# A change to a kernel

A Trainium2 kernel in Tile. Each change is traced through the code before it is run; then its result is given, and at the end why.

## The inputs

From the reference program:

~~~python
D_MODEL = 1024
BATCH = 1
SEQ = 512
DEPTH = 1
HEAD_DIM = 64
D_ATTN = D_MODEL // 2
D_RWKV = D_MODEL - D_ATTN
D_MIX = D_ATTN + D_RWKV
N_ATTN_HEADS = D_ATTN // HEAD_DIM
N_RWKV_HEADS = D_RWKV // HEAD_DIM
DILATED_BRANCHES = ((128, 1), (512, 4), (2048, 16))
Q_BLOCK = 128
LORA_DECAY = 32
LORA_AAA = 32
LORA_MV = 32
LORA_GATE = 96
D_FF = 4 * D_MODEL
NORM_EPS = 1e-6
GN_EPS = 64e-5
N_SHIFT = 3 * D_RWKV + LORA_DECAY + LORA_AAA + LORA_GATE
N_COLS_FIRST = 3 * D_ATTN + N_SHIFT
N_COLS_REST = N_COLS_FIRST + LORA_MV
N_ATTN_HEADS_2 = 8
ATTN_WIDTH = N_ATTN_HEADS_2 * HEAD_DIM
POOL_WIDTH = D_MODEL - ATTN_WIDTH
POOL_WINDOWS = (2, 4, 8, 16)
N_POOL_GROUPS = len(POOL_WINDOWS)
POOL_GROUP = POOL_WIDTH // N_POOL_GROUPS
IN_WIDTH = 3 * ATTN_WIDTH + POOL_WIDTH
MOBA_BLOCK = 256
MOBA_TOPK = 3
QUERY_CHUNK = 32
D_FF_2 = 4 * D_MODEL
EPS = 1e-6
_drawn_inputs = setup_inputs
def setup_inputs(seed=0):
    out = dict(first_inputs(seed))
    for name, value in second_inputs(seed + 1).items():
        if name != "x":
            out[name + "_2"] = value
    return out
def setup_inputs(seed=0):
    import zlib
    import numpy as np
    out = dict(_drawn_inputs(seed))
    spreads = {}
    factors = {'decay_up': 4.921,
     'aaa_a0': 3.62,
     'gn_w': 3.133,
     'gn_b': 8.0,
     'norm_mix_2': 7.107,
     'pool_scale_2': 21.851,
     'norm_mlp_2': 19.055,
     'norm_final_2': 7.401}
    for name, (base, spread) in spreads.items():
        noise = np.random.default_rng([zlib.crc32(name.encode()), seed]).standard_normal(out[name].shape)
        drawn = base * np.exp(spread * noise) if base else spread * noise
        out[name] = __import__('jax').numpy.asarray(drawn.astype(out[name].dtype))
    for name, factor in factors.items():
        out[name] = (out[name] * factor).astype(out[name].dtype)
    return out
~~~

## The kernel

This version passes the check below. Parts that the changes do not touch are left out, as marked.

~~~python
import math
from contextlib import ExitStack
import concourse.bass as bass
import concourse.tile as tile
from concourse import mybir
from concourse._compat import with_exitstack
from concourse.masks import make_identity
F32 = mybir.dt.float32
F32R = mybir.dt.float32r
BF = mybir.dt.bfloat16
I32 = mybir.dt.int32
AF = mybir.ActivationFunctionType
OP = mybir.AluOpType
AX = mybir.AxisListType
S, D, DA, DFF = 512, 1024, 512, 4096
NT = S // 128
KD = D // 128
H, HD = 8, 64
C = 64
NCH = S // C
DECAY = math.exp(-0.5)
BIG = 1.0e30
@with_exitstack
def kernel_body(
    ctx, tc, x, norm_mix_pre, norm_mix_post, norm_ffn_pre, norm_ffn_post, w_in_first, mu_shift,
    attn_out_gain, decay_w0, decay_up, aaa_a0, aaa_up, gate_up, k_k, k_a, r_k, gn_w, gn_b, w_out,
    w_ffn_up, w_ffn_down, norm_mix_2, w_in_2, w_pool_2, pool_scale_2, w_out_2, norm_mlp_2, w_up_2,
    w_down_2, norm_final_2, out, dbg=None,
):
    nc = tc.nc
    const = ctx.enter_context(tc.tile_pool(name="const", bufs=1))
    sb = ctx.enter_context(tc.tile_pool(name="sb", bufs=1))
    ps = ctx.enter_context(tc.tile_pool(name="ps", bufs=8, space=bass.MemoryType.PSUM))
    ctx.enter_context(tc.manual_schedule())
    def b8(shape, dt, name):
        return sb.tile(shape, dt, tag="b8", bufs=16, name=name)
    def t2(shape, name, dt=F32):
        return sb.tile(shape, dt, tag="t2", bufs=16, name=name)
    def t4(shape, name):
        return sb.tile(shape, F32, tag="t4", bufs=2, name=name)
    def small(w, name):
        return sb.tile([128, w], F32, tag="small", bufs=10, name=name)
    def tiny(name):
        return sb.tile([128, 2], F32, tag="tiny", bufs=16, name=name)
    def pt(shape, name):
        return ps.tile(shape, F32, tag="p", name=name)
    def dump(name, ap):
        if dbg is not None and name in dbg:
            nc.sync.dma_start(dbg[name], ap)
    clock = {"PE": 0.0, "V": 0.0, "A": 0.0, "G": 0.0, "D": 0.0}
    there = {}
    def at(x, eng=None):
        if isinstance(x, (tuple, list)):
            return max((at(y, eng) for y in x), default=0.0)
        if not isinstance(x, bass.AP):
            return 0.0
        t, by = there.get(x.tensor.name, (0.0, eng))
        return t + (0.06 if by == eng else 0.2)
    def ran(eng, dst, reads, cost, after=0.0):
        t = max(clock[eng], at(reads, eng), clock["PE"] - 1.0 if eng != "PE" else 0.0)
        clock[eng] = t + cost
        for d in dst:
            there[d.tensor.name] = t + cost + after, eng
    def lead(eng, t):
        return max(0.0, clock[eng] - t - clock["PE"])
    class Engine:
        RATE = {"V": (0.07, 960), "A": (0.09, 1200), "G": (0.06, 460)}
        def __init__(self, eng, real):
            self.eng, self.real = eng, real
        def __getattr__(self, name):
            f = getattr(self.real, name)
            def call(*args, **kw):
                aps = [x for x in list(args) + list(kw.values()) if isinstance(x, bass.AP)]
                dst = [kw.get("out", aps[0])] + ([kw["accum_out"]] if "accum_out" in kw else [])
                n = math.prod(aps[0].shape[1:])
                fixed, rate = self.RATE[self.eng]
                if name in ("memset", "tensor_copy", "tensor_scalar", "iota"):
                    rate *= 2
                ran(self.eng, dst, aps[1:], fixed + n / rate)
                return f(*args, **kw)
            return call
    V, A, G = Engine("V", nc.vector), Engine("A", nc.scalar), Engine("G", nc.gpsimd)
    def dma(dst, src):
        ran("D", [dst], [src], math.prod(dst.shape) / 9e4, 2.0)
        nc.sync.dma_start(dst, src)
    queue, side = [], []
    owed = [0.0]
    def bg(*gens):
        queue.append([[g, 0.0] for g in gens])
    def fork(gen):
        if not queue:
            queue.append([])
        queue[0].append([gen, 0.0])
    def step(task, group):
        try:
            x = next(task[0])
            task[1] = 0.0 if x is None else clock["PE"] + x if isinstance(x, (int, float)) else at(x)
        except StopIteration:
            group.remove(task)
    def pull(n=1, other=0.0):
        while queue and not queue[0]:
            queue.pop(0)
        some = False
        if queue:
            for task in list(queue[0]):
                if n > 0 and task[1] <= clock["PE"]:
                    step(task, queue[0])
                    some = True
                    n -= 1
        owed[0] += other
        while owed[0] >= 1.0:
            owed[0] -= 1.0
            some = beside() or some
        return some
    def beside():
        if side and side[0][1] <= clock["PE"]:
            step(side[0], side)
            return True
        return False
    def alone(other=1.0):
        if not pull(2, other):
            t = [task[1] for task in (queue[0] if queue else []) + side[:1]]
            clock["PE"] = max(clock["PE"] + 0.05, min(t, default=0.0))
    def drain():
        while queue:
            alone(0.0)
    def mm(o, a, b, **kw):
        m, n = math.prod(a.shape[1:]), math.prod(b.shape[1:])
        cost = max(n, 128) / 2400 if a.dtype == F32R else max(0.022, (4 if a.shape[0] > 64 else 2) * n / 2400)
        ran("PE", [o], [a, b], cost)
        nc.tensor.matmul(o, a, b, **kw)
    def tr(o, a):
        ran("PE", [o], [a], 0.107)
        nc.tensor.transpose(o, a, ident)
    RAW, WB = 3, 2
# ... lines 136 to 138 left out
    def w_load():
        j = done["load"]
        if j < len(plan):
            src, shape = plan[j]
            r = sb.tile(shape, F32, tag="raw", bufs=RAW, name="raw")
            dma(r, src)
            raws[j] = r
            done["load"] += 1
    def w_split():
        j = done["split"]
        if j < len(plan):
            shape = plan[j][1]
            h = sb.tile(shape, F32R, tag="wh", bufs=WB, name="wh")
            l = sb.tile(shape, F32R, tag="wl", bufs=WB, name="wl")
            r = raws.pop(j)
            A.copy(h, r)
            splitter[done["split"] % len(splitter)].tensor_tensor(l, r, h.bitcast(F32), op=OP.subtract)
            parts[j] = (h, l)
            done["split"] += 1
            w_load()
    def w_next():
        i = done["use"]
        while done["split"] < min(len(plan), i + WB):
            w_split()
        done["use"] += 1
        return parts.pop(i)
    def p_cols(w, c0, n=128):
        plan.append((w[:, c0:c0 + n].rearrange("(k p) c -> p k c", p=128), [128, 8, n]))
    def p_rows(w, r0, nr, c0, n):
        plan.append((w[r0:r0 + nr, c0:c0 + n].rearrange("(k p) c -> p k c", p=128), [128, nr // 128, n]))
    ATT_RW, RW_ATT = (0, 1, 2, 3, 4, 5, 6, 7), (4, 5, 6, 7, 0, 1, 2, 3)
    NA = 4
    w1, w2 = w_in_first, w_in_2[0]
    rw_cols = [3072, 3104] + [1536 + i * 512 + ft * 128 for ft in range(4) for i in (1, 0)]
    rw_cols += [2560 + ft * 128 for ft in range(4)]
    for c0 in rw_cols[:NA] + rw_cols:
        p_cols(w1, c0)
    def plan_qkv(w):
        for g in range(4):
            p_rows(w, g * 256, 256, 1024, 512)
        for ft in range(4):
            p_cols(w, ft * 128)
            p_cols(w, 512 + ft * 128)
    plan_qkv(w1)
    def plan_out(w, *orders):
        for ks in orders:
            for k in ks:
                p_rows(w, k * 128, 128, 0, 1024)
    def plan_ffn(wu, wd):
        for half in range(2):
            if half == 0:
                for r in range(2):
                    for m in range(NA):
                        p_cols(wu, m * 128)
            for m in range(NA if half == 0 else 0, 16):
                p_cols(wu, half * 2048 + m * 128)
            for c in range(2):
                for r in range(2 if half and c else 1):
                    for g in range(8):
                        p_rows(wd, half * 2048 + g * 256, 256, c * 512, 512)
# ... lines 199 to 209 left out
    plan_ffn(w_up_2[0], w_down_2[0])
    def mm3(o, lh, ll, rh, rl, first, last, rate=1, other=0.0):
        mm(o, lh, rh, start=first, stop=False)
        pull(rate, other)
        mm(o, lh, rl, start=False, stop=False)
        pull(rate, other)
        mm(o, ll, rh, start=False, stop=last)
        pull(rate, other)
    class Mixed:
        def __init__(self):
            self.p, self.ready = {}, set()
        def alloc(self, q, r):
            self.p[q, r] = b8([128, 2, 4, 256], F32R, "mix")
        def sl(self, q, t, part):
            return self.p[q, t // 2][:, part, :, (t % 2) * 128:(t % 2) * 128 + 128]
        def hi(self, k, a, b):
            return self.sl(k // 4, a // 128, 0)[:, k % 4]
        def lo(self, k, a, b):
            return self.sl(k // 4, a // 128, 1)[:, k % 4]
    class Pair:
        def __init__(self, n, name):
            self.h, self.l = [], []
            for _ in range(n // 4):
                self.h.append(b8([128, 4, 512], F32R, name + "h"))
                self.l.append(b8([128, 4, 512], F32R, name + "l"))
        def sl(self, q, t, part):
            return (self.l if part else self.h)[q][:, :, t * 128:(t + 1) * 128]
        def hi(self, k, a=0, b=512):
            return self.h[k // 4][:, k % 4, a:b]
        def lo(self, k, a=0, b=512):
            return self.l[k // 4][:, k % 4, a:b]
    def rstd_of(ss, w, n, eps):
        v = small(w, "var")
        V.tensor_scalar(v, ss, 1.0 / n, eps, op0=OP.mult, op1=OP.add)
        r = small(w, "rstd")
        G.tensor_tensor(r, v, mhalf[:, :w], op=OP.pow)
        return r
    def transpose_to(src, pair, q, t):
        p = pt([128, 4, 128], "tp")
        for k in range(4):
            tr(p[:, k, :], src[k] if isinstance(src, list) else src[:, k * 128:(k + 1) * 128])
        yield p
        ho, lo = pair.sl(q, t, 0), pair.sl(q, t, 1)
        A.copy(ho, p)
        V.tensor_tensor(lo, p, ho.bitcast(F32), op=OP.subtract)
        yield
    def norm_T(src, gain, pair, t):
        h = t4([128, D], "hn")
        j = t2([128, D], "junk", BF)
        ss = small(1, "ss")
        A.activation(j, src, AF.Square, accum_out=ss)
# ... lines 261 to 267 left out
        for q in range(2):
            yield from transpose_to(h[:, q * 512:(q + 1) * 512], pair, q, t)
    def bcast(src, dst):
        dma(dst, src.partition_broadcast(128))
        return dst
    def two_gains(a, b):
        g = b8([128, 2, D], F32, "gains")
        bcast(a, g[:, 0])
        bcast(b, g[:, 1])
        return [[g[:, i, c * 512:c * 512 + 512] for c in range(2)] for i in range(2)]
    def gain_of(a):
        g = [t2([128, 512], "gain") for _ in range(2)]
        for c in range(2):
            bcast(a[c * 512:c * 512 + 512], g[c])
        return g
    hp = Pair(8, "h")
    xres = [b8([128, 2, 1024], F32, "xres") for _ in range(2)]
    xx = [xres[t // 2][:, t % 2] for t in range(NT)]
    def load_x(t):
        dma(xx[t], x[0, t * 128:(t + 1) * 128, :])
    grow = t4([1, D], "grow")
    dma(grow, norm_mix_pre[0:1])
    load_x(0)
    load_x(1)
# ... lines 292 to 296 left out
    for r, src in ((PW0, decay_w0), (PA0, aaa_a0), (PKK, k_k), (PKA, k_a), (PPS, pool_scale_2)):
        dma(prow[r:r + 4], src[0].rearrange("(a b) -> a b", b=128))
    dma(prow[PRK:PRK + 4], r_k[0].rearrange("(a c) b -> a (c b)", c=2))
    dma(prow[PMU:PMU + 12], mu_shift[0, 0:1536].rearrange("(a b) -> a b", b=128))
    dma(prow[PML:PML + 1], mu_shift[0:1, 1536:1664])
    dma(prow[PML + 1:PML + 2], mu_shift[0:1, 1568:1696])
    mhalf = const.tile([128, 8], F32, name="mhalf")
    G.memset(mhalf, -0.5)
    ones = t2([1, 128], "ones")
    G.memset(ones, 1.0)
    g1 = b8([128, D], F32, "g1")
    for c in range(2):
        p = pt([128, 512], "gain")
        mm(p, ones, grow[:, c * 512:c * 512 + 512], start=True, stop=True)
        V.tensor_copy(g1[:, c * 512:c * 512 + 512], p)
    ident = const.tile([128, 128], F32, name="ident")
    make_identity(nc, ident)
    prm = const.tile([128, NPR], F32, name="prm")
    omu = const.tile([128, 14], F32, name="omu")
    masko = const.tile([128, 128], F32, name="masko")
    ind2 = const.tile([128, 2], F32, name="ind2")
    m1 = const.tile([128, 512], F32, name="m1")
    def col(i):
        return prm[:, i:i + 1]
    def delta_to(d):
        G.iota(d, pattern=[[-1, 512]], base=384, channel_multiplier=1, allow_small_or_imprecise_dtypes=True)
    def constants():
        p = pt([128, 128], "pp")
        nc.tensor.transpose(p[:, :NPR], prow, ident[:NPR, :NPR])
        V.tensor_copy(prm, p[:, :NPR])
        V.tensor_scalar(omu, prm[:, PMU:PMU + 14], -1.0, 1.0, op0=OP.mult, op1=OP.add)
        yield
        G.memset(masko, 1.0)
        for hf in range(2):
            rows = masko[hf * 64:hf * 64 + 64]
            G.affine_select(out=rows[:, 0:64], in_=rows[:, 0:64], pattern=[[1, 64]],
                            compare_op=OP.is_gt, fill=0.0, base=0, channel_multiplier=-1)
            G.affine_select(out=rows[:, 64:128], in_=rows[:, 64:128], pattern=[[1, 64]],
                            compare_op=OP.is_ge, fill=0.0, base=0, channel_multiplier=-1)
        G.memset(ind2, 0.0)
        for par in range(2):
            G.memset(ind2[par * 64:par * 64 + 64, par:par + 1], 1.0)
        yield
        work = b8([128, 4, 512], F32, "count")
        delta, di, cnt, tmp = (work[:, i] for i in range(4))
        di, dm = di.bitcast(I32), tmp.bitcast(I32)
        delta_to(delta)
        V.tensor_copy(di, delta)
        yield work
        V.tensor_scalar(cnt, delta, 128.0, None, op0=OP.is_le)
        yield work
        for d in (4, 16):
            V.tensor_single_scalar(dm, di, d - 1, op=OP.bitwise_and)
            yield work
            V.tensor_copy(tmp, dm)
            yield work
            V.scalar_tensor_tensor(cnt, tmp, 0.0, cnt, op0=OP.is_equal, op1=OP.add)
            yield work
        V.tensor_scalar(m1, cnt, 0.0, BIG, op0=OP.is_equal, op1=OP.mult)
        yield work
        for n in (2, 3):
            V.tensor_scalar(tmp, cnt, float(n), -math.log(n), op0=OP.is_equal, op1=OP.mult)
            yield work
            V.tensor_add(m1, m1, tmp)
            yield work
        V.tensor_scalar(tmp, delta, 0.0, BIG, op0=OP.is_lt, op1=OP.mult)
        yield work
        V.tensor_add(m1, m1, tmp)
        yield work
    def proj_feat(pair, a=0, b=512, rate=1, other=0.0, p=None):
        wh, wl = w_next()
        p = pt([128, 512], "pj") if p is None else p
        for k in range(KD):
            mm3(p[:, a:b], wh[:, k], wl[:, k], pair.hi(k, a, b), pair.lo(k, a, b), k == 0, k == KD - 1,
                rate, other / 3)
        return p
    def proj_tok(pair, rate=1):
        pv = [pt([128, 512], "pv") for _ in range(NT)]
        for g in range(4):
            wh, wl = w_next()
            for kk in range(2):
                k = 2 * g + kk
                for t in range(NT):
                    a, b_ = t * 128, (t + 1) * 128
                    mm3(pv[t], pair.hi(k, a, b_), pair.lo(k, a, b_), wh[:, kk], wl[:, kk], k == 0, k == KD - 1,
                        rate)
        dst = b8([128, 4, 512], F32, "vt")
        for t in range(NT):
            (V.tensor_copy if t % 2 else A.copy)(dst[:, t, :], pv[t])
        return dst
    def proj_halves(pair, n, rate=1):
        ps_ = [pt([128, 512], "pj") for _ in range(n)]
        splitter[:] = [V]
        for a, b in ((0, 256), (256, 512)):
            for p in ps_:
                proj_feat(pair, a, b, rate, p=p)
            if a == 0:
                drain()
        splitter[:] = [V]
        return ps_
    def proj_qk(pair, ft, rate=1, other=0.0):
        q, k = t2([128, 512], "q"), t2([128, 512], "k")
        A.activation(q, proj_feat(pair, rate=rate, other=other), AF.Copy, scale=-0.125)
        A.copy(k, proj_feat(pair, rate=rate, other=other))
        qk[ft] = q, k
    qk = {}
    scanm = t2([128, 512], "scanm")
    G.memset(scanm, 1.0)
    G.memset(scanm.rearrange("p (c t) -> p c t", t=C)[:, :, 0:1], 0.0)
    sxg = const.tile([128, 512], F32, name="sxg")
    bk = [b8([128, 2, 1024], F32, "bk") for _ in range(2)]
    xr = [b8([128, 2, 8, 2, 64], F32, "xr") for _ in range(2)]
    bkt = [b8([128, 4, 4, 128], F32, "bkt") for _ in range(2)]
    pcs = const.tile([128, 4, 8], F32, name="pcs")
    bss = const.tile([128, 4, 8], F32, name="bss")
    nn = const.tile([128, 8, 4], F32, name="nn")
    def ch(ap):
        return ap.rearrange("p (c t) -> p c t", t=C)
    def shift(p, i, name):
        s = t2([128, 512], "sh")
        G.memset(s[:, 0:1], 0.0)
        A.activation(s[:, 1:512], p[:, 0:511], AF.Identity, scale=col(PMU + i))
        V.scalar_tensor_tensor(s, p, omu[:, i:i + 1], s, op0=OP.mult, op1=OP.add)
        return s
    g01 = [norm_T(xx[t], [g1[:, 0:512], g1[:, 512:1024]], hp, t) for t in range(NT)]
    for _ in range(2):
        for g in g01[:2]:
            next(g)
    splitter[:] = [G]
    w_split()
    def second_weight():
        yield hp.h[1]
        w_split()
    bg(g01[0], g01[1], second_weight())
    drain()
    splitter[:] = [V]
    bg(g01[2], g01[3])
    first = proj_halves(hp, NA)
    ups = t4([128, 2, 512], "ups")
    for g in range(4):
        dma(ups[32 * g:32 * g + 32, 0], decay_up[0])
        dma(ups[32 * g:32 * g + 32, 1], aaa_up[0])
    consts = constants()
    next(consts)
    next(consts)
    upq = sb.tile([128, 2, 512], F32R, tag="t4", bufs=2, name="upq")
    tw = shift(first.pop(0), 12, "tw")
    A.activation(tw[0:32], tw[0:32], AF.Tanh)
    ag = shift(first.pop(0), 13, "ag")
    A.activation(sxg, ag, AF.Sigmoid)
    def stacked(z):
        q = t2([128, 512], "zq", F32R)
        for r0 in (0, 64):
            A.copy(q[r0:r0 + 32], z[0:32])
            V.tensor_tensor(q[r0 + 32:r0 + 64], z[0:32], q[0:32].bitcast(F32), op=OP.subtract)
        return q
    tw, ag = stacked(tw), stacked(ag)
    A.copy(upq, ups)
    V.tensor_tensor(upq[64:128], ups[64:128], upq[64:128].bitcast(F32), op=OP.subtract)
    def lora():
        for ft in range(4):
            b = bk[ft // 2][:, ft % 2]
            yield tw, ag, upq
            p = pt([128, 512], "lw")
            mm(p, upq[:, 0, ft * 128:(ft + 1) * 128], tw, start=True, stop=True)
            yield p
            sg = t2([128, 512], "sg")
            A.activation(sg, p, AF.Sigmoid, bias=col(PW0 + ft))
            p = pt([128, 512], "la")
            mm(p, upq[:, 1, ft * 128:(ft + 1) * 128], ag, start=True, stop=True)
            yield p, sg
            V.tensor_tensor_scan(b[:, 512:1024], scanm, sg, 0.0, op0=OP.mult, op1=OP.add)
            A.activation(b[:, 0:512], p, AF.Sigmoid, bias=col(PA0 + ft))
            yield
    def turn(ft, v):
        yield v
        p = pt([128, 4, 128], "vt")
        for t in range(NT):
            tr(p[:, t, :], v[:, t * 128:(t + 1) * 128])
        yield p
        for q in range(2):
            for e in range(2):
                r0 = 64 * e
                A.copy(uv[q][r0:r0 + 64, e::2, :, ft, :],
                       p[r0:r0 + 64, 2 * q:2 * q + 2].rearrange("p t (a v) -> p t a v", a=2))
            yield
    def heads(ft, k, r):
        b = bk[ft // 2][:, ft % 2]
        xa = xr[ft // 2][:, ft % 2]
        hd = b8([128, 4, 512], F32, "hd")
        P, Pi, km, aP = (hd[:, i] for i in range(4))
        yield b
        A.activation(P, b[:, 512:1024], AF.Exp, scale=-DECAY)
        V.tensor_scalar(km, b[:, 0:512], 1.0, col(PKA + ft), op0=OP.subtract, op1=OP.mult)
        k, r = (z() if callable(z) else z for z in (k, r))
        yield k
        sq = t2([128, 512], "sq")
        A.activation(sq, k, AF.Square, scale=col(PKK + ft))
        V.scalar_tensor_tensor(km, km, 1.0, k, op0=OP.add, op1=OP.mult)
        yield
        A.activation(Pi, b[:, 512:1024], AF.Exp, scale=DECAY)
        yield hd
        G.tensor_copy(pcs[:, ft, :], ch(P)[:, :, C - 1])
        G.tensor_tensor(aP, b[:, 0:512], Pi, op=OP.mult)
        bb = b.rearrange("p (c s t) -> p c s t", s=4, t=C)
        yield hd, sq
        V.tensor_tensor(bb[:, :, 0::3], km.rearrange("p (c s t) -> p c s t", s=2, t=C),
                        Pi.rearrange("p (c s t) -> p c s t", s=2, t=C), op=OP.mult)
        sums_ = pt([128, 4, 4], "bsp")
        for t in range(NT):
            mm(sums_[:, t, 2:4], sq[:, t * 128:(t + 1) * 128], ind2, start=True, stop=True)
        yield hd
        V.scalar_tensor_tensor(b.rearrange("p (c s) -> p c s", s=256)[:, :, 64:192],
                               k.rearrange("p (c s) -> p c s", s=128), col(PKK + ft),
                               aP.rearrange("p (c s) -> p c s", s=128), op0=OP.mult, op1=OP.mult)
        yield b
        bp = t4([128, 8, 128], "bp")
        G.tensor_tensor(bp, b.rearrange("p (c s) -> p c s", s=128),
                        pcs[:, ft, :, None].to_broadcast([128, 8, 128]), op=OP.mult)
        yield
        V.scalar_tensor_tensor(xa[:, :, 0, 1:C], ch(k)[:, :, 1:C], col(PKK + ft), ch(P)[:, :, 0:C - 1],
                               op0=OP.mult, op1=OP.mult)
        V.tensor_scalar(xa[:, :, 0, 0:1], ch(k)[:, :, 0:1], col(PKK + ft), None, op0=OP.mult)
        yield r
        rk = sq
        V.scalar_tensor_tensor(rk, r, col(PRK + ft), km, op0=OP.mult, op1=OP.mult)
        yield
        G.tensor_tensor(xa[:, :, 1, :], ch(r), ch(P), op=OP.mult)
        yield rk
        for t in range(NT):
            mm(sums_[:, t, 0:2], rk[:, t * 128:(t + 1) * 128], ind2, start=True, stop=True)
        yield sums_
        V.tensor_copy(bss[:, :, 2 * ft:2 * ft + 2], sums_[:, :, 0:2])
        V.tensor_copy(nn[:, ft::4, :], sums_[:, :, 2:4].rearrange("p t a -> p a t"))
        for q in range(2):
            yield bp
            p = pt([128, 4, 128], "bt")
            for c in range(4):
                tr(p[:, c, :], bp[:, 4 * q + c, :])
            yield p
            A.copy(bkt[q][:, :, ft, :], p)
    scr_n = nc.dram_tensor("scr_n", (2, 8, 8, 32), F32, kind="Internal").ap()
    scr_g = nc.dram_tensor("scr_g", (64, 64, 64), F32, kind="Internal").ap()
    scr_t = nc.dram_tensor("scr_t", (64, 32, 32), F32, kind="Internal").ap()
    scr_q = nc.dram_tensor("scr_q", (2, 64, 32, 32), F32, kind="Internal").ap()
    bg(lora())
    for ft in range(4):
        if first:
            z = [lambda p=p, i=i: shift(p, i * 4, "kr") for p, i in zip(first, (1, 0))]
            first = []
        else:
            z = [shift(proj_feat(hp), i * 4 + ft, "kr") for i in (1, 0)]
        (fork if ft % 2 else bg)(heads(ft, *z))
        if ft == 0:
            fork(consts)
    uv = [b8([128, 4, 2, 4, 64], F32, "uv") for _ in range(2)]
    for q in range(2):
        for c in range(4):
            r0 = 64 if c % 2 == 0 else 0
            G.memset(uv[q][r0:r0 + 64, c], 0.0)
    def attention(vt, mask, finish, lag=(2, 4)):
        units = [(ft, i, a) for ft in range(4) for i in range(NT) for a in range(2)]
        sc, pT, pvs, den, mxs = {}, {}, {}, {}, {}
        def scores(u):
            ft, i, a = units[u]
            n, r0 = (i + 1) * 128, a * 64
            if a == 0:
                den[ft, i], mxs[ft, i] = tiny("den"), tiny("max")
            p = pt([128, 512], "sc")
            mm(p[:, :n], qk[ft][0][r0:r0 + 64, i * 128:i * 128 + 128], qk[ft][1][r0:r0 + 64, 0:n],
               start=True, stop=True)
            s = t2([128, 512], "s")
            V.tensor_tensor_reduce(s[:, :n], p[:, :n], mask(2 * ft + a)[:, 512 - n:], 1.0, 3.0e38,
                                   op0=OP.add, op1=OP.min, accum_out=mxs[ft, i][:, a:a + 1])
            A.activation(s[:, :n], s[:, :n], AF.Exp, bias=mxs[ft, i][:, a:a + 1], scale=-1.0,
                         accum_out=den[ft, i][:, a:a + 1])
            sc[u] = s
        def trans(u):
            ft, i, a = units[u]
            s = sc.pop(u)
            p = pt([128, 4, 128], "ptp")
            for j in range(i + 1):
                tr(p[:, j, :], s[:, j * 128:(j + 1) * 128])
            pT[u] = t2([128, 4, 128], "pT")
            (A.copy if a else V.tensor_copy)(pT[u][:, :i + 1], p[:, :i + 1])
        def values(u):
            ft, i, a = units[u]
            if a == 0:
                pvs[0] = pt([128, 2, 64], "pv")
            t, h = pT.pop(u), 2 * ft + a
            for j in range(i + 1):
                mm(pvs[0][:, a, :], t[:, j, :], vt[:, j, h * 64:h * 64 + 64], start=(j == 0), stop=(j == i))
            if a == 1:
                rden = tiny("rden")
                V.reciprocal(rden, den.pop((ft, i)))
                o = qk[ft][0][:, i * 128:(i + 1) * 128].rearrange("p (a v) -> p a v", a=2)
                V.tensor_tensor(o, pvs.pop(0), rden[:, :, None].to_broadcast([128, 2, 64]), op=OP.mult)
                return finish(i) if ft == 3 else None
        fin, wait = [], []
        def finishing():
            if fin and at(wait) <= clock["PE"]:
                wait[:] = [next(fin[0], 0)]
                if wait[0] == 0:
                    fin.pop(0)
        for u in range(len(units) + lag[1]):
            if u < len(units):
                while units[u][0] not in qk:
                    yield 0.2
                yield qk[units[u][0]]
# ... lines 606 to 610 left out
            if lag[1] <= u:
                yield pT[u - lag[1]]
                f = values(u - lag[1])
                if f is not None:
                    fin.append(f)
        while fin:
            yield wait[:]
            finishing()
    mx = Mixed()
    def fin1(i):
# ... lines 621 to 626 left out
        s1 = small(1, "s1")
        V.tensor_reduce(s1, ss, axis=AX.X, op=OP.add)
        r = rstd_of(s1, 1, 512, 1e-6)
        yield r
        for k in range(4):
            V.scalar_tensor_tensor(o[:, k], qk[k][0][:, sl], r, vecs["ag"][:, k * 128:(k + 1) * 128],
                                   op0=OP.mult, op1=OP.mult)
        of = o.rearrange("p f v -> p (f v)")
        dump("at%d" % i, of)
        yield o
        yield from turned(i, [o[:, k] for k in range(4)])
    def fin2(i):
        yield from turned(i, [qk[k][0][:, i * 128:(i + 1) * 128] for k in range(4)])
    def turned(i, src):
        if i % 2 == 0:
            mx.alloc(0, i // 2)
        yield src
        yield from transpose_to(src, mx, 0, i)
        mx.ready.add((0, i))
    om = []
    def unit(ft, par, c):
        return om[c // 2][:, (c % 2) * 8 + par * 4 + ft, :]
    def chunk_products():
        p = pt([32, 128], "n2")
        tr(p, nn.rearrange("p h t -> p (h t)"))
        n2 = t2([32, 128], "n2s")
        V.tensor_scalar(n2, p, 1e-24, None, op0=OP.max)
        for b_ in range(2):
            dma(scr_n[b_].rearrange("h (t c) s -> (h t) c s", c=2),
                n2.rearrange("p (c b s) -> p c b s", c=2, b=2)[:, :, b_])
        for c in range(NCH):
            if c % 2 == 0:
                om.append(b8([128, 16, 128], F32, "om"))
            for par in range(2):
                r0 = par * 64
                p = pt([128, 4, 128], "o")
                for ft in range(4):
                    mm(p[:, ft, :], bk[ft // 2][r0:r0 + 64, ft % 2, c * 128:(c + 1) * 128],
                       xr[ft // 2][r0:r0 + 64, ft % 2, c].rearrange("p a t -> p (a t)"), start=True, stop=True)
                u0 = (c % 2) * 8 + par * 4
                V.tensor_tensor(om[c // 2][:, u0:u0 + 4, :], p,
                                masko[:, None, :].to_broadcast([128, 4, 128]), op=OP.mult)
                yield
            rb = 64 * (1 - c % 2)
            dma(scr_g[c:64:8].rearrange("u s t -> s u t"),
                om[c // 2][rb:rb + 64, (c % 2) * 8:(c % 2) * 8 + 8, 0:64])
        dump("om", om[0])
    def inverse():
        dd = small(32, "dd")
        dma(dd, scr_n.rearrange("b h c s -> (b h c) s"))
        gin = t4([128, 32, 32], "gin")
        for b_ in range(2):
            r0 = 32 * b_
            dma(gin[64 * b_:64 * b_ + 64], scr_g[:, r0:r0 + 32, r0:r0 + 32])
        ti = t4([128, 32, 32], "ti")
        G.memset(ti, 0.0)
        yield dd, gin
        rd = small(32, "rd")
        V.reciprocal(rd, dd)
        V.tensor_copy(ti.rearrange("p a b -> p (a b)")[:, 0::33], rd)
        V.tensor_tensor(gin, gin, rd[:, None, :].to_broadcast([128, 32, 32]), op=OP.mult)
        yield gin
        for j in range(31):
            ni, ncol = 31 - j, j + 1
            o = t2([128, ni, ncol], "outer")
            V.tensor_tensor(o, gin[:, j, j + 1:, None].to_broadcast([128, ni, ncol]),
                            ti[:, j:j + 1, 0:ncol].to_broadcast([128, ni, ncol]), op=OP.mult)
            V.tensor_tensor(ti[:, j + 1:, 0:ncol], ti[:, j + 1:, 0:ncol], o, op=OP.subtract)
            yield lead("V", 1.0)
        dma(scr_t, ti[0:64])
        V.tensor_scalar(gin, ti.rearrange("p i c -> p c i"), -1.0, None, op0=OP.mult)
        dma(scr_q.rearrange("b u s t -> (b u) s t"), gin)
        yield 0.1
        th = b8([128, 32, 64], F32, "th")
        ths.append(th)
        t11 = t4([128, 32, 32], "t11")
        for e in range(2):
            r0 = 64 * (1 - e)
            dma(t11[r0:r0 + 32], scr_t[e::2].rearrange("u i c -> i u c"))
        for par in range(2):
            G.memset(th[par * 64 + 32:par * 64 + 64, :, 0:32], 0.0)
            for b_ in range(2):
                r0 = par * 64 + b_ * 32
                dma(th[r0:r0 + 32, :, b_ * 32:b_ * 32 + 32],
                                  scr_q[b_, par * 32:par * 32 + 32].rearrange("u s t -> s u t"))
        yield t11, th
        fs = t4([128, 2, 16, 32], "fs")
        for e in range(2):
            r0 = 64 * (1 - e)
            p = pt([128, 16, 32], "f")
            for ft in range(4):
                for cp in range(4):
                    for par in range(2):
                        mm(p[par * 64 + 32:par * 64 + 64, ft * 4 + cp, :],
                           unit(ft, par, 2 * cp + e)[r0:r0 + 32, 32:64],
                           t11[r0:r0 + 32, par * 16 + ft * 4 + cp, :], start=True, stop=True)
                yield
            for par in range(2):
                q0 = par * 64 + 32
                (A.copy if par else V.tensor_copy)(fs[q0:q0 + 32, e], p[q0:q0 + 32])
        yield fs
        for e in range(2):
# ... lines 729 to 736 left out
            for par in range(2):
                q0 = par * 64
                V.tensor_scalar(th[q0:q0 + 32].rearrange("p (i e) t -> p i e t", e=2)[:, :, e, 32:64],
                                p[q0:q0 + 32], -1.0, None, op0=OP.mult)
            yield
        dump("th", th)
    ths = []
    def out_pass(r, ks, rate, ready):
        ts = (2 * r, 2 * r + 1)
        pj = {t: [pt([128, 512], "po") for _ in range(2)] for t in ts}
        for k in ks:
            while not ready(k // 4, ts):
                alone()
            wh, wl = w_next()
            for t in ts:
                a, b_ = t * 128, (t + 1) * 128
                for c in range(2):
                    sl = slice(c * 512, c * 512 + 512)
                    mm3(pj[t][c], mx.hi(k, a, b_), mx.lo(k, a, b_), wh[:, 0, sl], wl[:, 0, sl],
                        k == ks[0], k == ks[-1], rate[0], rate[1] / 3)
        return pj
    bg(chunk_products())
    bg(inverse())
    for ft in range(4):
        fork(turn(ft, shift(proj_feat(hp), 8 + ft, "v")))
    splitter[:] = [G]
    vt = proj_tok(hp)
    splitter[:] = [V]
    vecs = {}
    def load_vec():
        vec = b8([128, 4, 512], F32, "vec")
        for i, (name, src) in enumerate((("ag", attn_out_gain), ("gw", gn_w), ("gb", gn_b))):
            vecs[name] = bcast(src[0], vec[:, i])
        vecs["gu"] = vec[:, 3]
        G.memset(vec[0:32, 3], 0.0)
        dma(vec[32:128, 3], gate_up[0])
    bvq = {}
    def bonus(t):
        while t > 1 and (1, t - 2) not in mx.ready:
            yield 0.3
        b = t4([128, 2, 512], "bvq")
        bv = b[:, 0].rearrange("p (f a v) -> p f a v", f=4, a=2)
        for ee in range(2):
            r0 = 64 * ee
            c = 2 * t + ee
            G.tensor_tensor(
                bv[r0:r0 + 64].rearrange("p f a v -> p a f v"), uv[c // 4][r0:r0 + 64, c % 4],
                bss[r0:r0 + 64, t].rearrange("p (f a) -> p a f", a=2)[:, :, :, None].to_broadcast([64, 2, 4, 64]),
                op=OP.mult)
            yield b
        while not vecs:
            yield 0.3
        G.tensor_tensor(b[:, 0], b[:, 0], vecs["gb"], op=OP.add)
        bvq[t] = b[:, 0], b[:, 1]
        yield
    def group_norm(t, yt):
        while t and (1, t - 1) not in mx.ready or chunk_of[0] < 4 or not vecs:
            yield 0.3
        y = yt.rearrange("p f a v -> p (f a) v")
        yf = yt.rearrange("p f a v -> p (f a v)")
        def bc(ap):
            return ap[:, :, None].to_broadcast([128, 8, 64])
        while t not in bvq:
            yield 0.3
        bvf, sq = bvq[t]
        yield yt
        mean = small(8, "mean")
        V.tensor_reduce(mean, y, axis=AX.X, op=OP.add)
        V.tensor_scalar(mean, mean, 1.0 / HD, None, op0=OP.mult)
        yield mean
        V.tensor_tensor(y, y, bc(mean), op=OP.subtract)
        yield yt
        j = sq.rearrange("p (h v) -> p h v", v=64)
        A.activation(j, y, AF.Square)
        yield j
        var = small(8, "var")
        V.tensor_reduce(var, j, axis=AX.X, op=OP.add)
        rs = rstd_of(var, 8, HD, 64e-5)
        yield rs
        V.tensor_tensor(y, y, bc(rs), op=OP.mult)
        yield yt
        V.tensor_tensor(yf, yf, vecs["gw"], op=OP.mult)
        yield yt, bvf
        V.tensor_tensor(yf, yf, bvf, op=OP.add)
        p = pt([128, 512], "gate")
        mm(p, sxg[:, t * 128:(t + 1) * 128], vecs["gu"], start=True, stop=True)
        yield yt, p
        V.tensor_tensor(yf, yf, p, op=OP.mult)
        dump("rw%d" % t, yf)
        yield yt
        if t % 2 == 0:
            mx.alloc(1, t // 2)
        yield from transpose_to(yf, mx, 1, t)
        mx.ready.add((1, t))
    gp = {}
    def rows(par):
        return slice(par * 64, par * 64 + 64)
    def keys_values(c):
        gp[c] = pt([128, 4, 64], "gp")
        for ft in range(4):
            for par in range(2):
                mm(gp[c][rows(par), ft], unit(ft, par, c)[:, 0:64], uv[c // 4][:, c % 4, par, ft, :],
                   start=(ft == 0), stop=(c == 0), skip_group_check=True)
    SR = 1.3
    chunk_of = [-1]
    def chain():
        th, st, yt = ths[0], None, None
        keys_values(0)
        for c in range(NCH):
            q, cc, e = c // 4, c % 4, c % 2
            chunk_of[0] = c
            if e == 0:
                fork(bonus(c // 2))
            bh = 64 * (1 - e)
            g = gp.pop(c)
            if c:
                yield st
# ... lines 854 to 858 left out
            gs = sb.tile([128, 4, 64], F32, tag="gs", bufs=1, name="gs")
            A.copy(gs, g)
            if c and c + 1 < NCH:
                sps = sb.tile([128, 4, 64], F32, tag="sps", bufs=1, name="sps")
# ... lines 863 to 866 left out
            for par in range(2):
                r = rows(par)
                up = pt([128, 4, 64], "up")
                for ft in range(4):
                    mm(up[bh:bh + 64, ft], th[r, ft * 8 + c, :], gs[r, ft], start=True, stop=True)
                (A.copy if par else V.tensor_copy)(uv[q][bh:bh + 64, cc, par], up[bh:bh + 64])
            yp = pt([128, 4, 64], "yp")
            if c:
# ... lines 875 to 880 left out
            if c + 1 < NCH:
# ... lines 882 to 886 left out
                st = sb.tile([128, 4, 64], F32, tag="st", bufs=2, name="st")
                if c:
                    V.tensor_tensor(st, sp, sps, op=OP.add)
                else:
                    V.tensor_copy(st, sp)
            for ft in range(4):
                for par in range(2):
                    mm(yp[rows(par), ft], unit(ft, par, c)[:, 64:128], uv[q][:, cc, par, ft, :],
                       start=(ft == 0 and c == 0), stop=True, skip_group_check=True)
            if e == 0:
                yt = t2([128, 4, 2, 64], "yt")
            for par in range(2):
                A.copy(yt[e * 64:e * 64 + 64, :, par], yp[rows(par)])
            yield
            if e == 1:
                dump("y%d" % (c // 2), yt)
                fork(group_norm(c // 2, yt))
        chunk_of[0] = NCH
    def add_normed(t, src, gain):
        ss = small(2, "ss")
        j = t2([128, D], "junk", BF)
        g = t4([128, D], "gained")
        for c in range(2):
            sl = slice(c * 512, c * 512 + 512)
            A.activation(j[:, sl], src[c], AF.Square, accum_out=ss[:, c:c + 1])
            V.tensor_tensor(g[:, sl], src[c], gain[c], op=OP.mult)
            yield
        yield from add_scaled(t, ss, g)
    def add_scaled(t, ss, g):
        yield ss
        s1 = small(1, "s1")
        V.tensor_tensor(s1, ss[:, 0:1], ss[:, 1:2], op=OP.add)
        r = rstd_of(s1, 1, D, 1e-6)
        yield r, g
        for c in range(2):
            sl = slice(c * 512, c * 512 + 512)
            V.scalar_tensor_tensor(xx[t][:, sl], g[:, sl], r, xx[t][:, sl], op0=OP.mult, op1=OP.add)
            yield
        yield xx[t]
    def in_mx(q, ts):
        return all((q, t) in mx.ready for t in ts)
    bg(chain())
    side.append([attention(vt, lambda h: m1, fin1), 0.0])
    for ft in range(4):
        proj_qk(hp, ft, 1, SR)
# ... lines 932 to 942 left out
    hp = Pair(8, "h")
    def fin_out1(t, pj):
        yield from add_normed(t, pj, gpost)
        dump("x1_%d" % t, xx[t])
        yield from norm_T(xx[t], gains["f"], hp, t)
# ... lines 948 to 950 left out
    bg(*[fin_out1(t, pj[t]) for t in pj])
    def ffn(pair, acc, first, before, early, finish, rate=1):
        def squares(jobs, f):
            for m, p in jobs:
                yield p
                r = t2([128, 512], "relu")
                A.activation(r, p, AF.Relu)
                yield r
                V.tensor_tensor(r, r, r, op=OP.mult)
                A.copy(f.hi(m), r)
                yield f.hi(m)
                V.tensor_tensor(f.lo(m), r, f.hi(m).bitcast(F32), op=OP.subtract)
# ... lines 963 to 973 left out
                def end(t, p, c, half=half):
                    o = acc[t][:, c * 512:c * 512 + 512]
                    if first and half == 0:
                        A.copy(o, p)
                    else:
                        yield p
                        V.tensor_tensor(o, p, o, op=OP.add)
                        yield o
                    if half:
                        yield from (finish if c else early)(t)
# ... lines 984 to 999 left out
    def before1():
        gains["h"] = Pair(8, "h")
    sums = {}
    def early1(t):
        sums[t] = sb.tile([128, 2], F32, tag="sums", bufs=4, name="sums")
        j = t2([128, 512], "junk", BF)
        o = acc[t][:, 0:512]
        A.activation(j, o, AF.Square, accum_out=sums[t][:, 0:1])
        yield j
        V.tensor_tensor(o, o, gains["p"][0], op=OP.mult)
        yield
    def fin_ffn1(t):
        j = t2([128, 512], "junk", BF)
        o = acc[t][:, 512:1024]
        A.activation(j, o, AF.Square, accum_out=sums[t][:, 1:2])
        yield j
        V.tensor_tensor(o, o, gains["p"][1], op=OP.mult)
        yield from add_scaled(t, sums[t], acc[t])
        dump("x2_%d" % t, xx[t])
        yield from norm_T(xx[t], gains["m"], gains["h"], t)
# ... lines 1020 to 1023 left out
    hp = gains["h"]
    qk = {}
    for ft, p in enumerate(proj_halves(hp, NA)):
# ... lines 1027 to 1031 left out
    icnt = const.tile([128, 16], F32, name="icnt")
# ... lines 1033 to 1069 left out
        V.tensor_tensor(m, m, u, op=OP.subtract)
# ... lines 1071 to 1075 left out
        A.activation(y, p, AF.Identity, scale=col(PPS + gi))
# ... lines 1077 to 1087 left out
    for ft in range(4):
        A.activation(keys[ft][0], proj_feat(hp, other=RS2), AF.Copy, scale=-0.125)
        qk[ft] = keys[ft]
    for gi in range(4):
        fork(pool(gi, proj_feat(hp, other=RS2)))
    def in_mx2(q, ts):
        return all((q, t) in mx.ready for t in (range(4) if q else ts))
    gl2, gains["e"] = two_gains(norm_mlp_2[0], norm_final_2)
    hp = Pair(8, "h")
    def fin_out2(t, pj):
        for c in range(2):
            sl = slice(c * 512, c * 512 + 512)
            V.tensor_tensor(xx[t][:, sl], pj[c], xx[t][:, sl], op=OP.add)
            yield xx[t]
        dump("x3_%d" % t, xx[t])
        yield from norm_T(xx[t], gl2, hp, t)
# ... lines 1104 to 1107 left out
    def early2(t):
        sums[t] = sb.tile([128, 2], F32, tag="sums", bufs=4, name="sums")
        j = t2([128, 512], "junk", BF)
        A.activation(j, xx[t][:, 0:512], AF.Square, accum_out=sums[t][:, 0:1])
        yield
# ... lines 1113 to 1128 left out
_INS = ['x', 'norm_mix_pre', 'norm_mix_post', 'norm_ffn_pre', 'norm_ffn_post', 'w_in_first', 'mu_shift',
# ... lines 1130 to 1132 left out
_OUTS = [((1, 512, 1024), 'float32')]
def kernel(**inputs):
# ... lines 1135 to 1141 left out
    for name in _INS:
        a = _np.ascontiguousarray(inputs[name])
        arrays[f"in_{name}_dram"] = a
        args.append(nc.dram_tensor(f"in_{name}_dram", a.shape, _mybir.dt.from_np(a.dtype), kind="ExternalInput").ap())
    for i, (shape, dtype) in enumerate(_OUTS):
        dt = _mybir.dt.from_np(_np.dtype(dtype))
        args.append(nc.dram_tensor(f"out_{i}_dram", shape, dt, kind="ExternalOutput").ap())
# ... lines 1149 to 1154 left out
~~~

## The check

Each version is built for the chip and then run in the instruction-level simulator with its race detector on. The run must end, and the outputs must be finite and agree with the reference within bounds. A version can fail by a data race, a semaphore race, a deadlock, NaN or inf, wrong values, a read of memory that it has not written, or a refusal by the build. The simulator fills memory that was never written with NaN and refuses most reads of bytes that still belong to an earlier tile. Tile gives a tile its slot at its first write; tiles of one tag take their slots in the order in which the code first writes them, while other ready work may be reordered; a deadlock over slots is found when the kernel is built. The race detector takes semaphore waits and drains, with what follows from them, as order. Queue order serves between TensorE's matmuls and transposes, except in the row-tile case below; on another engine it does not order a compute instruction's write after an earlier compute instruction's read, whatever the distance. It also counts as data races, when nothing orders them, two engines on one PSUM bank and 32-partition quadrant, reads included; two matmuls from different row tiles of one tiling mode into one bank and quadrant; and two Pool instructions in which different Q7 cores both read or both write the same 16 partitions, the cores being counted from each operand's start partition. A wait on an engine's compute instruction covers its earlier compute instructions. Most reads of SBUF or PSUM bytes last written under another tensor's name are refused, padding included.

## Change 1, to the kernel above

~~~diff
--- before.py
+++ after.py
@@ -384,7 +384,7 @@
         for t in range(NT):
             (V.tensor_copy if t % 2 else A.copy)(dst[:, t, :], pv[t])
         return dst
-    def proj_halves(pair, n, rate=1):
+    def proj_halves(pair, n, rate=1, then=None):
         ps_ = [pt([128, 512], "pj") for _ in range(n)]
         splitter[:] = [V]
         for a, b in ((0, 256), (256, 512)):
@@ -392,6 +392,8 @@
                 proj_feat(pair, a, b, rate, p=p)
             if a == 0:
                 drain()
+                if then is not None:
+                    bg(then())
         splitter[:] = [V]
         return ps_
     def proj_qk(pair, ft, rate=1, other=0.0):
@@ -431,29 +433,37 @@
     drain()
     splitter[:] = [V]
     bg(g01[2], g01[3])
-    first = proj_halves(hp, NA)
-    ups = t4([128, 2, 512], "ups")
+    def lora_up():
+        yield upr
+        A.copy(upq, upr)
+        yield upq
+        V.tensor_tensor(upq[64:128], upr[64:128], upq[64:128].bitcast(F32), op=OP.subtract)
+        yield
+    upr, upq = b8([128, 2, 512], F32, "upr"), b8([128, 2, 512], F32R, "upq")
     for g in range(4):
-        dma(ups[32 * g:32 * g + 32, 0], decay_up[0])
-        dma(ups[32 * g:32 * g + 32, 1], aaa_up[0])
+        dma(upr[32 * g:32 * g + 32, 0], decay_up[0])
+        dma(upr[32 * g:32 * g + 32, 1], aaa_up[0])
+    first = proj_halves(hp, NA, then=lora_up)
     consts = constants()
     next(consts)
     next(consts)
-    upq = sb.tile([128, 2, 512], F32R, tag="t4", bufs=2, name="upq")
-    tw = shift(first.pop(0), 12, "tw")
-    A.activation(tw[0:32], tw[0:32], AF.Tanh)
-    ag = shift(first.pop(0), 13, "ag")
-    A.activation(sxg, ag, AF.Sigmoid)
-    def stacked(z):
+    def stacked(p, i, act):
+        z = shift(p, 12 + i, "zs")
+        if act is not None:
+            yield z
+            A.activation(z[0:32], z[0:32], act)
+        yield z
         q = t2([128, 512], "zq", F32R)
         for r0 in (0, 64):
             A.copy(q[r0:r0 + 32], z[0:32])
+        yield q
+        for r0 in (0, 64):
             V.tensor_tensor(q[r0 + 32:r0 + 64], z[0:32], q[0:32].bitcast(F32), op=OP.subtract)
-        return q
-    tw, ag = stacked(tw), stacked(ag)
-    A.copy(upq, ups)
-    V.tensor_tensor(upq[64:128], ups[64:128], upq[64:128].bitcast(F32), op=OP.subtract)
-    def lora():
+        return q, z
+    ups = set()
+    def lora(pw, pa):
+        tw, _ = yield from stacked(pw, 0, AF.Tanh)
+        ag, z = yield from stacked(pa, 1, None)
         for ft in range(4):
             b = bk[ft // 2][:, ft % 2]
             yield tw, ag, upq
@@ -467,7 +477,9 @@
             yield p, sg
             V.tensor_tensor_scan(b[:, 512:1024], scanm, sg, 0.0, op0=OP.mult, op1=OP.add)
             A.activation(b[:, 0:512], p, AF.Sigmoid, bias=col(PA0 + ft))
+            ups.add(ft)
             yield
+        A.activation(sxg, z, AF.Sigmoid)
     def turn(ft, v):
         yield v
         p = pt([128, 4, 128], "vt")
@@ -485,6 +497,8 @@
         xa = xr[ft // 2][:, ft % 2]
         hd = b8([128, 4, 512], F32, "hd")
         P, Pi, km, aP = (hd[:, i] for i in range(4))
+        while ft not in ups:
+            yield 0.2
         yield b
         A.activation(P, b[:, 512:1024], AF.Exp, scale=-DECAY)
         V.tensor_scalar(km, b[:, 0:512], 1.0, col(PKA + ft), op0=OP.subtract, op1=OP.mult)
@@ -539,14 +553,17 @@
     scr_g = nc.dram_tensor("scr_g", (64, 64, 64), F32, kind="Internal").ap()
     scr_t = nc.dram_tensor("scr_t", (64, 32, 32), F32, kind="Internal").ap()
     scr_q = nc.dram_tensor("scr_q", (2, 64, 32, 32), F32, kind="Internal").ap()
-    bg(lora())
+    bg(lora(first.pop(0), first.pop(0)))
     for ft in range(4):
         if first:
             z = [lambda p=p, i=i: shift(p, i * 4, "kr") for p, i in zip(first, (1, 0))]
             first = []
         else:
             z = [shift(proj_feat(hp), i * 4 + ft, "kr") for i in (1, 0)]
-        (fork if ft % 2 else bg)(heads(ft, *z))
+        if ft % 2 and queue:
+            queue[-1].append([heads(ft, *z), 0.0])
+        else:
+            bg(heads(ft, *z))
         if ft == 0:
             fork(consts)
     uv = [b8([128, 4, 2, 4, 64], F32, "uv") for _ in range(2)]
~~~

### Trace

1. Hunks, in order.
- `proj_halves` gains `then`, queued by `bg(then())` after the half-way `drain()`.
- `ups`/`upq` leave tag t4 (2 slots). `upr` and `upq`, both [128,2,512], take tag b8 (16 slots of 8 KiB). The DMAs move ahead of `proj_halves`, and the split of `upq` becomes `lora_up`.
- `stacked` becomes a generator that includes the shift and tanh. `lora` takes two PSUM tiles, fills the set `ups`, and writes `sxg` last.
- `heads` spins on `ft not in ups`.
- Odd `heads` join `queue[-1]`, not `queue[0]`.

2. `then`: is anything queued under it? `drain()` loops while `queue` is non-empty, so `g01[2]` and `g01[3]` are finished. `bg` then makes one new group, stepped by the second half's 4·8·3 = 96 pulls. If some of it were left over, it would be `queue[0]`, ahead of the lora group, and `pull` takes only from `queue[0]`. Emission order therefore holds: the `upq` writes precede lora's matmuls.

3. `upr`: who writes its bytes? For g = 0..3 the DMAs fill partitions 32g..32g+31 of both planes, so partitions 0..127 are covered. `A.copy(upq, upr)` reads exactly that. The subtract reads `upr[64:128]` and `upq[64:128]`, both starting at partition 64, so VectorE's two SBUF inputs share a quadrant. The output is F32R at the same place, as before. The write after the copy is in place on one tile and is covered by Tile's dependencies.

4. b8 slots early. `hp` 4, `xres` 2, `g1` 1 and `upr` 1 make 8 at the DMAs. `upq` comes after the drain, when the last readers of `g1` and of the two `xres` have been emitted, giving 6; `upr` then goes, leaving 5. "count" and two `bk` give 8. Are `hd`, `xr` and `bkt` written while `upq` and "count" live? `fork(consts)` at ft 0 joins `queue[0]`, which is lora's group or the one before it; no pull lies between `bg(lora(...))` and that fork. `heads(0)` is in a later group, so it starts only once lora and consts are exhausted. With heads running: `hp` 4, `bk` 2, `xr` 2, `bkt` 2, two `hd`, `uv` 2 = 14, as without the change. With lora running: 4+1+1+2+2 = 10. `upq` adds nothing to the peak.

5. Later b8 pressure: `om` (4), `vt` and `th` come while `hp` may still be read by `proj_qk`. The placement of `om` and `th` against the last read of `hp` depends on the emission clocks, with 12 tiles (4+2+2+2+2) held before `om`. 12 + 4 + 1 exceeds 16, so the passing kernel must emit some of these after releases, and the change shifts the clocks. Where that falls cannot be formed from the printed lines (932 to 942 are left out). This stays an open risk of a slot cycle, not a finding.

6. t4: removing `ups` and `upq` only frees slots. `hn`, `grow`, `bp` and later tiles remain, and nothing new uses the tag.

7. PSUM slots (8). `first` holds 4 tiles; "pp" in `constants` makes 5, as before, since `next(consts)` came before the shifts there too. Tiles 0 and 1 are now held until lora's shifts. During ft 1: 4 held + one "pj" = 5; after the shifts at most 2 held + "pj" + "lw" + "la" = 5. Heads 0 and 1 run with "bsp" 2, "bt" 2, "pj" 1 and at most two of `first`: 7. Should lora lag to `proj_tok`, 4 "pv" + 4 held = 8, and `shift` needs no new PSUM; it then frees two for "lw" and "la". No write waits on a release that can only be emitted later.

8. Argument order: `lora(first.pop(0), first.pop(0))` evaluates left to right, so `pw` is column 3072 and `pa` is 3104. `shift(p, 12 + i, ...)` gives 12 and 13, the old indices. The remaining two go to `zip(first, (1, 0))`, and the lambdas bind `p` and `i` by default, so emptying `first` is harmless.

9. `stacked` by values. For `tw`: tanh on `z[0:32]`, copies to q rows 0..31 and 64..95, residuals to 32..63 and 96..127. All 128 rows are written before `mm(p, upq..., tw)`. For `ag`: no activation before stacking, and `z` is returned untouched. `A.activation(sxg, z, AF.Sigmoid)` at lora's end reads the same value as the old line. Moving the subtract after both copies changes nothing: each reads `z[0:32]` and `q[0:32]`. Both inputs begin at partition 0.

10. Does `sxg` have its writer before its reader? `group_norm` is forked by `chain`, queued groups after lora. Lora's group must be empty first, so the write is emitted first. `prm` and `omu`, used in `shift`, come from the first `next(consts)`, before `bg(lora(...))`.

11. `while ft not in ups: yield 0.2`: can it spin for ever? Lora adds 0..3 in turn, always in a group ahead of any heads. If lora's group is gone, all four are present. `heads` reads `b` only afterwards; the scan and sigmoid that fill `b` were emitted before `ups.add(ft)`.

12. `queue[-1]` for ft 1 and 3: for ft 1 the last group is heads 0's, queued at ft 0. An emptied list still standing there accepts the append, as `pull` pops only when empty on its next call. With `queue` empty, `bg` is taken. Neither path loses a task, and `chunk_products` is queued after them.

13. t2 slots (16): `scanm`, `z` and `q` for each stack, "sg", and six eager "kr" tiles (ft 1..3) total at most about 13 while lora runs. Under heads: 8 "kr", 2 "sq", 4 shifted v = 14. Each fits.

14. Weighing. Values and writers agree with the old program, and every added access lies on Tile-tracked tiles. The riskiest new access is the delayed read of the two held PSUM tiles by `shift` in lora, closed by the count in step 7. The remaining doubt is step 5: a slot deadlock if shifted emission packs b8 more tightly. A pass is forecast, with deadlock the likeliest failure.

Verdict before the run: it passes the check (chance of passing: 73 in 100).

### Result

The version passed the check.

## Why change 1 passed

A near version read memory that it had not written, or went out of bounds:

~~~text
RuntimeError: Attempt to read data for sbuf tensor bk_117 (id: 27) accessed memory that's uninitialized
~~~

From that version to this one:

~~~diff
--- before.py
+++ after.py
@@ -461,4 +461,5 @@
             V.tensor_tensor(q[r0 + 32:r0 + 64], z[0:32], q[0:32].bitcast(F32), op=OP.subtract)
         return q, z
+    ups = set()
     def lora(pw, pa):
         tw, _ = yield from stacked(pw, 0, AF.Tanh)
@@ -477,4 +478,5 @@
             V.tensor_tensor_scan(b[:, 512:1024], scanm, sg, 0.0, op0=OP.mult, op1=OP.add)
             A.activation(b[:, 0:512], p, AF.Sigmoid, bias=col(PA0 + ft))
+            ups.add(ft)
             yield
         A.activation(sxg, z, AF.Sigmoid)
@@ -496,4 +498,6 @@
         hd = b8([128, 4, 512], F32, "hd")
         P, Pi, km, aP = (hd[:, i] for i in range(4))
+        while ft not in ups:
+            yield 0.2
         yield b
         A.activation(P, b[:, 512:1024], AF.Exp, scale=-DECAY)
@@ -557,5 +561,8 @@
         else:
             z = [shift(proj_feat(hp), i * 4 + ft, "kr") for i in (1, 0)]
-        (fork if ft % 2 else bg)(heads(ft, *z))
+        if ft % 2 and queue:
+            queue[-1].append([heads(ft, *z), 0.0])
+        else:
+            bg(heads(ft, *z))
         if ft == 0:
             fork(consts)
~~~

The weak place is `heads` for ft 1 reading `b = bk[ft // 2][:, ft % 2]` before `lora` has emitted the scan and sigmoid that fill it. In the code, `fork` appends to `queue[0]`. This change moved the shift, tanh and stacking, with their yields, into `lora`, so likely its group still stands at `queue[0]` when ft 1 is forked, and `heads` is stepped beside it. `yield b` holds nothing back: `there.get(x.tensor.name, (0.0, eng))` makes an unwritten tensor ready at once, and the name covers the whole `bk` tile, which ft 0 and ft 1 share.

The near version read uninitialized `bk_117`. The message names no reader; likely it is the `Exp` on `b[:, 512:1024]`. The differing lines are `while ft not in ups`, with `ups.add(ft)` after both writers, and `queue[-1].append(...)`, which places odd heads behind lora's group. Either looks sufficient alone; not run.

The earlier kernel also used `fork`, but it stacked before `bg(lora())`, so likely its shorter `lora` was done within the 48 pulls of ft 1's two projections. The rule, from code and message: a read issued before the first writer of its bytes finds bytes that its tile has not written.

On a chip. No chip run of this version is shown, and a pass in the simulator leaves that open.

The trace in hindsight. Steps 11 and 12 decide the case: the writers of `b` are emitted "before `ups.add(ft)`", and odd heads join a group behind lora. Step 14 calls the held PSUM tiles the riskiest access; the near version shows that it was `bk`, and no step says that `fork` would have put `heads` beside `lora`. Step 5 rested on lines left out; the pass settles its doubt about a b8 slot cycle for the build and the simulator.

To carry over. When work moves into a queued generator in a kernel that emits by such queues, check for each consumer forked into the head group that its writer has been emitted first, since a readiness estimate that treats unwritten tensors as ready does not hold it back.
